# Pooling-layer projection phase: when and in what order the windowed-sum steps of the two channel blocks are queued

A Trainium2 kernel in Tile, reviewed for correctness before it was run.

## The reference

~~~python
import jax, jax.numpy as jnp
from jax import lax
import numpy as np
D_MODEL = 1024
BATCH = 1
SEQ = 2048
DEPTH = 2
GRID_W = 64
CTX_LEN = 256
N_MIXERS = 3
NORM_EPS = 1e-6
A_WIDTH = 2 * D_MODEL
A_CHUNK = 128
A_GROUPS = 8
B_WIDTH = 2 * D_MODEL
B_WINDOWS = (2, 4, 8, 16)
B_GROUP_W = B_WIDTH // len(B_WINDOWS)
C_HEAD_DIM = 64
C_Q_HEADS = D_MODEL // C_HEAD_DIM
C_KV_HEADS = C_Q_HEADS // 4
C_GROUP = C_Q_HEADS // C_KV_HEADS
C_QW = C_Q_HEADS * C_HEAD_DIM
C_KVW = C_KV_HEADS * C_HEAD_DIM
C_WINDOW = 128
C_BLOCK = 128
ROPE_THETA = 10000.0
kernel_name = 'hybrid_gmlp_pool_swa_prefix_dit'
def _rmsnorm(x, g):
    xf = x.astype(jnp.float32)
    y = xf * lax.rsqrt(jnp.mean(xf * xf, axis=-1, keepdims=True) + NORM_EPS)
    return (y * g.astype(jnp.float32)).astype(x.dtype)
def _layernorm(x, g, b):
    xf = x.astype(jnp.float32)
    mu = jnp.mean(xf, axis=-1, keepdims=True)
    var = jnp.mean(jnp.square(xf - mu), axis=-1, keepdims=True)
    y = (xf - mu) * lax.rsqrt(var + NORM_EPS) * g.astype(jnp.float32) + b.astype(jnp.float32)
    return y.astype(x.dtype)
def _chunk_gmlp(h, w_in, vn_g, vn_b, w_s, b_s, w_out):
    bn, L, _ = h.shape
    u, v, gate = jnp.split(h @ w_in, 3, axis=-1)
    u = jax.nn.gelu(u)
    v = _layernorm(jax.nn.gelu(v), vn_g, vn_b)
    vc = v.reshape(bn, L // A_CHUNK, A_CHUNK, A_GROUPS, A_WIDTH // A_GROUPS)
    s = jnp.einsum('gpq,bnqgc->bnpgc', w_s, vc) + b_s.T[None, None, :, :, None]
    y = u * s.reshape(bn, L, A_WIDTH)
    return (y * jax.nn.silu(gate)) @ w_out
def _centred_mean(p, w):
    bn, L, ch = p.shape
    cs = jnp.concatenate([jnp.zeros((bn, 1, ch), jnp.float32),
                          jnp.cumsum(p.astype(jnp.float32), axis=1)], axis=1)
    t = jnp.arange(L)
    lo = jnp.clip(t - w // 2, 0, L)
    hi = jnp.clip(t + w // 2, 0, L)
    cnt = (hi - lo).astype(jnp.float32)
    return ((cs[:, hi] - cs[:, lo]) / cnt[None, :, None]).astype(p.dtype)
def _multiscale_pool(h, w_in, w_grp, scale, w_out):
    p, gate = jnp.split(h @ w_in, 2, axis=-1)
    groups = jnp.split(p, len(B_WINDOWS), axis=-1)
    pooled = jnp.stack([_centred_mean(g, w) - g for g, w in zip(groups, B_WINDOWS)], axis=2)
    mixed = jnp.einsum('blgc,gcd->blgd', pooled, w_grp).reshape(h.shape[0], h.shape[1], B_WIDTH) * scale
    return (mixed * jax.nn.silu(gate)) @ w_out
def _axial_rope_tables(rows):
    row = jnp.repeat(jnp.arange(rows), GRID_W).astype(jnp.float32)
    col = jnp.tile(jnp.arange(GRID_W), rows).astype(jnp.float32)
    n_freq = C_HEAD_DIM // 4
    inv = ROPE_THETA ** (-jnp.arange(n_freq, dtype=jnp.float32) / n_freq)
    ang = jnp.concatenate([row[:, None] * inv, col[:, None] * inv], axis=-1)
    return jnp.cos(ang), jnp.sin(ang)
def _apply_rope(x, cos, sin):
    shp = (1, cos.shape[0]) + (1,) * (x.ndim - 3) + (cos.shape[1],)
    c = cos.reshape(shp)
    s = sin.reshape(shp)
    x1, x2 = jnp.split(x.astype(jnp.float32), 2, axis=-1)
    return jnp.concatenate([x1 * c - x2 * s, x2 * c + x1 * s], axis=-1).astype(x.dtype)
def _heads_q(t):
    return t.reshape(t.shape[:2] + (C_KV_HEADS, C_GROUP, C_HEAD_DIM))
def _heads_kv(t):
    return t.reshape(t.shape[:2] + (C_KV_HEADS, C_HEAD_DIM))
def _banded_attention(q, k, v, kc, vc, sink):
    bn, S = q.shape[:2]
    lc = kc.shape[1]
    nb = S // C_BLOCK
    span = C_BLOCK + 2 * C_WINDOW
    pad = ((0, 0), (C_WINDOW, C_WINDOW), (0, 0), (0, 0))
    kp = jnp.pad(k, pad)
    vp = jnp.pad(v, pad)
    scale = C_HEAD_DIM ** -0.5
    rel = jnp.arange(C_BLOCK)[:, None] + C_WINDOW - jnp.arange(span)[None, :]
    band = jnp.abs(rel) <= C_WINDOW
    sink_b = sink.astype(jnp.float32).reshape(C_KV_HEADS, C_GROUP)[None, :, :, None, None]
    neg = jnp.finfo(jnp.float32).min
    def one_block(n):
        start = n * C_BLOCK
        qb = lax.dynamic_slice_in_dim(q, start, C_BLOCK, axis=1)
        kb = lax.dynamic_slice_in_dim(kp, start, span, axis=1)
        vb = lax.dynamic_slice_in_dim(vp, start, span, axis=1)
        kpos = start - C_WINDOW + jnp.arange(span)
        valid = band & ((kpos >= 0) & (kpos < S))[None, :]
        s_loc = jnp.einsum('bqkgd,bskd->bkgqs', qb, kb).astype(jnp.float32) * scale
        s_loc = jnp.where(valid, s_loc, neg)
        s_ctx = jnp.einsum('bqkgd,bskd->bkgqs', qb, kc).astype(jnp.float32) * scale
        s_snk = jnp.broadcast_to(sink_b, s_loc.shape[:-1] + (1,))
        p = jax.nn.softmax(jnp.concatenate([s_loc, s_ctx, s_snk], axis=-1), axis=-1)
        p_loc = p[..., :span].astype(v.dtype)
        p_ctx = p[..., span:span + lc].astype(v.dtype)
        return (jnp.einsum('bkgqs,bskd->bqkgd', p_loc, vb)
                + jnp.einsum('bkgqs,bskd->bqkgd', p_ctx, vc))
    outs = lax.map(one_block, jnp.arange(nb))
    return jnp.moveaxis(outs, 0, 1).reshape(bn, S, C_QW)
def _context_attention(qc, kc, vc, sink):
    scale = C_HEAD_DIM ** -0.5
    s = jnp.einsum('bqkgd,bskd->bkgqs', qc, kc).astype(jnp.float32) * scale
    sink_b = sink.astype(jnp.float32).reshape(C_KV_HEADS, C_GROUP)[None, :, :, None, None]
    s = jnp.concatenate([s, jnp.broadcast_to(sink_b, s.shape[:-1] + (1,))], axis=-1)
    p = jax.nn.softmax(s, axis=-1)[..., :-1].astype(vc.dtype)
    o = jnp.einsum('bkgqs,bskd->bqkgd', p, vc)
    return o.reshape(qc.shape[0], qc.shape[1], C_QW)
def _n_of_kind(kind):
    return len(range(kind, DEPTH, N_MIXERS))
def setup_inputs(seed: int = 0) -> dict:
    key = jax.random.key(seed)
    ks = iter(jax.random.split(key, 32))
    nrm = lambda shape, s: jax.random.normal(next(ks), shape, jnp.float32) * s
    nA, nB, nC = _n_of_kind(0), _n_of_kind(1), _n_of_kind(2)
    D = D_MODEL
    return {
        'x': nrm((BATCH, SEQ, D), 1.0),
        'c': nrm((BATCH, D), 1.0),
        'ctx': nrm((BATCH, CTX_LEN, D), 1.0),
        'c_ctx': nrm((D,), 1.0),
        'ada_w': nrm((DEPTH, D, 3 * D), 0.5 * D ** -0.5),
        'ada_b': nrm((DEPTH, 3 * D), 0.02),
        'norm_g': 1.0 + nrm((DEPTH, D), 0.02),
        'final_g': 1.0 + nrm((D,), 0.02),
        'gmlp_w_in': nrm((nA, D, 3 * A_WIDTH), D ** -0.5),
        'gmlp_vnorm_g': 1.0 + nrm((nA, A_WIDTH), 0.02),
        'gmlp_vnorm_b': nrm((nA, A_WIDTH), 0.02),
        'gmlp_w_s': nrm((nA, A_GROUPS, A_CHUNK, A_CHUNK), A_CHUNK ** -0.5),
        'gmlp_b_s': 1.0 + nrm((nA, A_GROUPS, A_CHUNK), 0.02),
        'gmlp_w_out': nrm((nA, A_WIDTH, D), A_WIDTH ** -0.5),
        'pool_w_in': nrm((nB, D, 2 * B_WIDTH), D ** -0.5),
        'pool_w_grp': nrm((nB, len(B_WINDOWS), B_GROUP_W, B_GROUP_W), B_GROUP_W ** -0.5),
        'pool_scale': 1.0 + nrm((nB, B_WIDTH), 0.1),
        'pool_w_out': nrm((nB, B_WIDTH, D), B_WIDTH ** -0.5),
        'attn_w_in': nrm((nC, D, 2 * C_QW + 2 * C_KVW), D ** -0.5),
        'attn_sink': nrm((nC, C_Q_HEADS), 1.0),
        'attn_w_out': nrm((nC, C_QW, D), C_QW ** -0.5),
    }
def reference(x, c, ctx, c_ctx, ada_w, ada_b, norm_g, final_g,
              gmlp_w_in, gmlp_vnorm_g, gmlp_vnorm_b, gmlp_w_s, gmlp_b_s, gmlp_w_out,
              pool_w_in, pool_w_grp, pool_scale, pool_w_out,
              attn_w_in, attn_sink, attn_w_out):
    ROWS = x.shape[1] // GRID_W
    cos, sin = _axial_rope_tables(ROWS)
    cond_lat = jax.nn.silu(c.astype(jnp.float32))
    cond_ctx = jax.nn.silu(c_ctx.astype(jnp.float32))
    for i in range(DEPTH):
        kind = i % N_MIXERS
        j = i // N_MIXERS
        ctx_out = any(l % N_MIXERS == 2 for l in range(i + 1, DEPTH))
        ctx_in = ctx_out or kind == 2
        shift, scale, gate = jnp.split((cond_lat @ ada_w[i] + ada_b[i]).astype(x.dtype), 3, axis=-1)
        h = _rmsnorm(x, norm_g[i]) * (1 + scale[:, None]) + shift[:, None]
        if ctx_in:
            shift_c, scale_c, gate_c = jnp.split((cond_ctx @ ada_w[i] + ada_b[i]).astype(ctx.dtype), 3, axis=-1)
            hc = _rmsnorm(ctx, norm_g[i]) * (1 + scale_c) + shift_c
        if kind == 0:
            args = (gmlp_w_in[j], gmlp_vnorm_g[j], gmlp_vnorm_b[j], gmlp_w_s[j], gmlp_b_s[j], gmlp_w_out[j])
            y = _chunk_gmlp(h, *args)
            if ctx_out:
                yc = _chunk_gmlp(hc, *args)
        elif kind == 1:
            args = (pool_w_in[j], pool_w_grp[j], pool_scale[j], pool_w_out[j])
            y = _multiscale_pool(h, *args)
            if ctx_out:
                yc = _multiscale_pool(hc, *args)
        else:
            w_in = attn_w_in[j]
            q, k, v, g_att = jnp.split(h @ w_in, [C_QW, C_QW + C_KVW, C_QW + 2 * C_KVW], axis=-1)
            q = _apply_rope(_heads_q(q), cos, sin)
            k = _apply_rope(_heads_kv(k), cos, sin)
            v = _heads_kv(v)
            kc, vc = jnp.split(hc @ w_in[:, C_QW:C_QW + 2 * C_KVW], 2, axis=-1)
            kc = _heads_kv(kc)
            vc = _heads_kv(vc)
            o = _banded_attention(q, k, v, kc, vc, attn_sink[j])
            y = (o * jax.nn.silu(g_att)) @ attn_w_out[j]
            if ctx_out:
                qc = _heads_q(hc @ w_in[:, :C_QW])
                gc = hc @ w_in[:, C_QW + 2 * C_KVW:]
                yc = (_context_attention(qc, kc, vc, attn_sink[j]) * jax.nn.silu(gc)) @ attn_w_out[j]
        x = x + gate[:, None] * y
        if ctx_out:
            ctx = ctx + gate_c * yc
    return _rmsnorm(x, final_g)
_first_inputs = setup_inputs
def setup_inputs(seed=0):
    import zlib
    import numpy as np
    out = dict(_first_inputs(seed))
    spreads = {}
    factors = {'ada_b': 2.738,
     'norm_g': 6.745,
     'final_g': 2.871,
     'gmlp_vnorm_g': 8.0,
     'gmlp_vnorm_b': 8.0,
     'gmlp_b_s': 8.0,
     'pool_scale': 3.297}
    for name, (base, spread) in spreads.items():
        noise = np.random.default_rng([zlib.crc32(name.encode()), seed]).standard_normal(out[name].shape)
        drawn = base * np.exp(spread * noise) if base else spread * noise
        out[name] = __import__('jax').numpy.asarray(drawn.astype(out[name].dtype))
    for name, factor in factors.items():
        out[name] = (out[name] * factor).astype(out[name].dtype)
    return out
_narrow_inputs = setup_inputs
def setup_inputs(seed=0):
    out = dict(_narrow_inputs(seed))
    wider = {'final_g': 3.37, 'gmlp_vnorm_g': 4.19, 'gmlp_vnorm_b': 4.3, 'gmlp_b_s': 4.42}
    for name, times in wider.items():
        mean = out[name].mean()
        out[name] = (mean + times * (out[name] - mean)).astype(out[name].dtype)
    return out
_drawn_inputs = setup_inputs
def setup_inputs(seed=0):
    import zlib
    import numpy as np
    out = dict(_drawn_inputs(seed))
    spreads = {}
    factors = {}
    for name, (base, spread) in spreads.items():
        noise = np.random.default_rng([zlib.crc32(name.encode()), seed]).standard_normal(out[name].shape)
        drawn = base * np.exp(spread * noise) if base else spread * noise
        out[name] = __import__('jax').numpy.asarray(drawn.astype(out[name].dtype))
    for name, factor in factors.items():
        out[name] = (out[name] * factor).astype(out[name].dtype)
    return out
~~~

## The kernel before

This version deadlocked:

~~~text
DeadlockException: Deadlock detected!
Tile pc_14836 (needed by I-14838, InstMemset from kernel.py::795) is waiting for a slot of tag 'pc' (without tag= or offset=, a tile's tag is its name) of pool 'wk1' (bufs=3); all of that tag's slots are held by pc_14515, pc_14516, pc_14835.
Tile sw_14685 (needed by I-14686, InstTensorTensor from kernel.py::771) is waiting for a slot of tag 'sw' (without tag= or offset=, a tile's tag is its name) of pool 'wk1' (bufs=2); all of that tag's slots are held by sw_14638, sw_14660.
Tile whi_15497 (needed by I-15499, InstTensorCopy from kernel.py::84) is waiting for a slot of tag 'whi' (without tag= or offset=, a tile's tag is its name) of pool 'pair' (bufs=10); all of that tag's slots are held by whi_14840, whi_14860, whi_14879, whi_15101, whi_15149, whi_15169, whi_15188, whi_15410, whi_15458, whi_15478.
Tile raw_15552 (needed by I-15553, InstDMACopy from kernel.py::92) is waiting for a slot of tag 'raw' (without tag= or offset=, a tile's tag is its name) of pool 'raw' (bufs=4); all of that tag's slots are held by raw_15408, raw_15431, raw_15476, raw_15514.
If the tiles on a line above must be live at the same time, raise bufs= for their tag or give some of them another tag.
  line 926, in kernel: with _tile.TileContext(nc) as tc:
~~~

Parts that the change does not touch are left out, as marked.

~~~python
from collections import deque
from contextlib import ExitStack
from functools import partial
import numpy as np
import concourse.bass as bass
import concourse.tile as tile
from concourse import mybir
from concourse.masks import make_identity
from concourse._compat import with_exitstack
F32 = mybir.dt.float32
F32R = mybir.dt.float32r
AF = mybir.ActivationFunctionType
ALU = mybir.AluOpType
P = 128
D = 1024
L = 2048
KD = D // P
NC = 16
TB = 512
W2 = 2 * TB
WIN = (2, 4, 8, 16)
EPS = 1e-6
SMALL = (("c", KD), ("ada_b0", 24), ("ada_b1", 24), ("norm_g0", KD), ("norm_g1", KD),
         ("vn_g", NC), ("vn_b", NC), ("pool_scale", NC), ("final_g", KD))
NPAIR = 10
LAST = ((W2 - 8, 388), (W2 + 380, 388), (W2 + 768, 256))
class Stream:
    LEAD = 4
# ... lines 29 to 47 left out
def hybrid_kernel(ctx: ExitStack, tc: tile.TileContext, a: dict):
    nc = tc.nc
    cst = ctx.enter_context(tc.tile_pool(name="cst", bufs=1))
    big = ctx.enter_context(tc.tile_pool(name="big", bufs=1))
    pair_pool = ctx.enter_context(tc.tile_pool(name="pair", bufs=NPAIR))
    raw_pool = ctx.enter_context(tc.tile_pool(name="raw", bufs=4))
    sp = ctx.enter_context(tc.tile_pool(name="sp", bufs=2))
    ps = ctx.enter_context(tc.tile_pool(name="ps", bufs=8, space=bass.MemoryType.PSUM))
    dram = ctx.enter_context(tc.tile_pool(name="dram", bufs=1, space=bass.MemoryType.DRAM))
    wf_d = dram.tile([8, 2, P, 2, 4, P], F32, name="wf_d")
    t_d = dram.tile([2, 8, 2, P, W2], F32, name="t_d")
    x1_d = dram.tile([KD, P, L], F32, name="x1_d")
    x2_d = dram.tile([KD, P, W2], F32, name="x2_d")
    s_d = dram.tile([NC, P, L], F32, name="s_d")
    y_d = dram.tile([NC, P, L], F32, name="y_d")
    mx_d = dram.tile([NC, P, L], F32, name="mx_d")
    gs_d = dram.tile([NC, P, L], F32, name="gs_d")
    hs_d = dram.tile([4, 4, P, TB], F32, name="hs_d")
    bt_d = dram.tile([P, L], F32, name="bt_d")
    BIG = {"A": 6, "V": 4, "Q": 2, "X": 2}
    def bigtile(tag, dtype=F32R, name="big"):
        return big.tile([P, W2 * 2], dtype, name=name, tag=tag, bufs=BIG[tag])
    wk = None
    WK = {}
    def work(tag, width=512):
        return wk.tile([P, WK[tag][0]], F32, name=tag, tag=tag, bufs=WK[tag][1])[:, 0:width]
    def bank(name="ps"):
        return ps.tile([P, 512], F32, name=name, tag="ps")
# ... lines 76 to 82 left out
    def put(pair, src):
        nc.scalar.copy(pair[0], src)
        nc.vector.tensor_sub(pair[1], src, pair[0].bitcast(F32))
    side = deque()
    def do_side(n=1000):
        for _ in range(min(n, len(side))):
            side.popleft()()
    st = Stream()
    def st_load(dst, src):
# ... lines 92 to 95 left out
    def new_pair():
        return (pair_pool.tile([P, 512], F32R, name="whi", tag="whi"),
                pair_pool.tile([P, 512], F32R, name="wlo", tag="wlo"))
    def raw_tile():
        return raw_pool.tile([P, W2], F32, name="raw", tag="raw")
# ... lines 101 to 113 left out
    ORDER = (1, 2, 6, 5, 7, 3, 4)
# ... lines 115 to 163 left out
    def fusion_jobs(g):
        rhs, lhs = [], [[], []]
        for kh in range(2):
            for cc in range(4):
                if kh == 0 and cc % 2 == 0:
                    rhs += halves(lambda cc=cc: a["pool_grp"][g, cc // 2], 512 if g == 0 and cc == 0 else W2)
                lhs[kh].append(half_job(lambda kh=kh, cc=cc: a["pool_wpT"][g, cc, :, kh * 512:kh * 512 + 512]))
        return rhs, lhs
    def v_jobs():
# ... lines 173 to 235 left out
    FIRST = ((0, 508), (508, 508))
# ... lines 237 to 241 left out
    wk = l0_stack.enter_context(tc.tile_pool(name="wk0", bufs=1))
# ... lines 243 to 245 left out
    smalls = cst.tile([P, sum(w for _, w in SMALL)], F32, name="smalls")
    nc.gpsimd.dma_start(smalls, a["smalls"])
    small, o = {}, 0
    for name, w in SMALL:
# ... lines 250 to 254 left out
    ident = cst.tile([P, P], F32, name="ident")
    make_identity(nc, ident)
    ones = cst.tile([P, P], F32, name="ones")
    nc.gpsimd.memset(ones, 1.0)
    nhalf = cst.tile([P, 4], F32, name="nhalf")
    nc.gpsimd.memset(nhalf, -0.5)
    for t in (vg, vb, psc):
        nc.gpsimd.tensor_scalar_mul(t, t, 0.5)
    warm = bank("warm")
    for i in range(10):
        nc.tensor.matmul(warm[:, 0:P], ones, ones, start=True, stop=True)
    th8 = cst.tile([P, KD], F32, name="th8")
    nc.scalar.activation(th8, c_sb, AF.Tanh, scale=0.5)
    cond = cst.tile([P, KD], F32, name="cond")
    nc.vector.scalar_tensor_tensor(cond, th8, 1.0, c_sb, ALU.add, ALU.mult)
    nc.vector.tensor_scalar_mul(cond, cond, 0.5)
    mod = [cst.tile([P, 24], F32, name=f"mod{i}") for i in range(2)]
    acol = [cst.tile([P, KD], F32, name=f"acol{i}") for i in range(2)]
# ... lines 273 to 308 left out
    def rsqrt(out, v, tmp):
        pw, cols = v.shape
        power = nc.gpsimd.tensor_tensor(out, v, nhalf[:pw, 0:cols], ALU.pow).ins
        nc.vector.tensor_mul(tmp, out, out)
        nc.vector.tensor_mul(tmp, tmp, v)
# ... lines 314 to 316 left out
    class Rms:
# ... lines 318 to 328 left out
        def root(self):
# ... lines 330 to 335 left out
            msq = sp.tile([P, 4], F32, name="msq")
            self.r = sp.tile([P, 4], F32, name="r0")
            tmp = sp.tile([P, 4], F32, name="r1")
# ... lines 339 to 351 left out
        def spread(self, keep=False):
            n = self.n
            pr = bank("pr")
            for t, dg in enumerate(self.dg):
                w = min(P, n - t * P)
                nc.tensor.matmul(pr[:, t * P:t * P + w], ones[:w, :], dg, start=True, stop=True)
            if keep:
                self.out = pr[:, 0:n]
                return
            self.out = sp.tile([P, 512], F32, name="rrow", tag="rrow", bufs=2)[:, 0:n]
            nc.scalar.copy(self.out, pr[:, 0:n])
        def steps(self, row):
            def step(d):
                self.square(row(d), d == 0)
# ... lines 366 to 387 left out
    QN = {"A11": ("A", 0), "A12": ("A", 0), "A22": ("A", 0), "A21": ("Q", 0),
          "S1": ("V", 0), "S3": ("V", 0), "S2": ("Q", 0), "S4": ("X", 0)}
    class Rows:
# ... lines 391 to 448 left out
        def early_sums(self):
            def make(k):
# ... lines 451 to 460 left out
                for j, t in enumerate((h11, h22, h21, h12)):
                    nc.gpsimd.dma_start(hs_d[j, k], t)
            names = [(name, j, k) for j, name in enumerate(("S2", "S1", "S3", "S4")) for k in range(4)]
            def fetch(i):
# ... lines 465 to 474 left out
    NAME = {1: "A11", 6: "S2", 2: "A12", 7: "S3", 4: "A22", 5: "S1", 3: "S4"}
# ... lines 476 to 505 left out
    def fuse(g):
        rhs, lhs = jf[g]
        stores = []
        for kh in range(2):
            pf = [bank("pf") for _ in range(4)]
            for cc in range(4):
                x = st.get(rhs[cc])
                w = st.get(lhs[kh][cc])
                for k in range(4):
                    mm3(pf[k], part(w, every, slice(k * P, (k + 1) * P)), x, cc == 0, cc == 3)
                do_side(1 if g < 3 else 5)
            t = bigtile("QAVV"[g], F32, "fst")
            for kk in range(4):
                dst = t[:, kk * 512:kk * 512 + 512]
                nc.scalar.copy(dst, pf[kk])
                stores.append(partial(
                    nc.gpsimd.dma_start,
                    wf_d[(g % 2) * 4:(g % 2) * 4 + 4, kh, :, g // 2, kk, :].rearrange("j p n -> p j n"),
                    dst.rearrange("p (j n) -> p j n", j=4)))
        return stores
    def sum_quarters(m, c, q):
# ... lines 527 to 532 left out
        def sums():
# ... lines 534 to 538 left out
            for j in range(4):
                nc.gpsimd.dma_start(t_d[m, c, j // 2, :, (j % 2) * 512:(j % 2) * 512 + 512], box[j])
        return [fetch, sums]
    def paired(jobs):
# ... lines 543 to 551 left out
    ada = ada_steps(0, 0, 16, lambda: bigtile("V", F32, "araw"), lambda: bigtile("X", F32, "aacc"))
    rs = rms0[0].steps(row_start)
    rows = Rows(0, [src0(0), src0(1)], rms0)
    rest = lambda: None
    side.extend([ada[0], rs[0], rs[1], ada[1], rs[2], rest, ada[2], rs[3], rs[4], ada[3], rs[5], rest, ada[4], rs[6], rs[7], rest, ada[5],
                 rest, ada[6], rs[8], rest, ada[7], rs[9], rest, ada[8], rs[10], ada[9]] + rows.half_steps(0, xb))
    def late(f):
        with tc.issue_after(rms0[0].pow):
            f()
    for g in range(4):
        stores = fuse(g)
        side.extend(partial(late, f) for f in stores)
    do_side()
    def spatial_steps(first):
# ... lines 566 to 571 left out
        def make():
            bt, wsT = box
            bsb = raw_tile()
            load(bsb, a["b_s"].broadcast_to([P, 8 * P]))
            nc.gpsimd.tensor_scalar_mul(bsb, bsb, 0.5)
            for q in range(2):
                pw = bank("pw")
                nc.tensor.matmul(pw, ones, wsT[:, q * 512:q * 512 + 512], start=True, stop=True)
                for g in range(4 * q, 4 * q + 4):
                    for c in (2 * g, 2 * g + 1):
                        nc.vector.scalar_tensor_tensor(
                            bt[:, c * P:(c + 1) * P], pw[:, (g % 4) * P:(g % 4 + 1) * P], vb[:, c:c + 1],
                            bsb[:, g * P:(g + 1) * P], ALU.mult, ALU.add)
            nc.gpsimd.dma_start(bt_d, bt)
        return box, [fetch, make] if first else [fetch]
    def a_phase(b, rows, sgu):
# ... lines 588 to 591 left out
        bst = [sp.tile([P, 4, 6], F32, name="bst", tag="bst", bufs=4) for _ in range(4)]
        pace = (len(side) + 13) // 14
        for n in range(4):
            for t in range(4):
# ... lines 596 to 602 left out
                nc.vector.bn_stats(bst[t][:, n, :], v[t][:, n * 512:(n + 1) * 512])
                if n == 3:
                    mv = sp.tile([P, 2], F32, name="mv", tag="mv", bufs=2)
                    nc.vector.bn_aggr(mv, bst[t].rearrange("p a b -> p (a b)"))
                    ve = sp.tile([P, 1], F32, name="ve", tag="ve", bufs=2)
                    nc.vector.tensor_scalar_add(ve, mv[:, 1:2], EPS)
                    rs = sp.tile([P, 1], F32, name="rs", tag="rs", bufs=2)
                    rt = sp.tile([P, 1], F32, name="rt", tag="rt", bufs=2)
                    rsqrt(rs, ve, rt)
                    sh = sp.tile([P, 1], F32, name="sh", tag="sh", bufs=2)
                    nc.vector.tensor_scalar(sh, mv[:, 0:1], rs, -1.0, ALU.mult, ALU.mult)
                    nc.vector.tensor_scalar(v[t][:, 0:W2], v[t][:, 0:W2], mv[:, 0:1], rs, ALU.subtract, ALU.mult)
                    nc.scalar.activation(v[t][:, W2:2 * W2], v[t][:, W2:2 * W2], AF.Identity, bias=sh, scale=rs)
                do_side(pace)
        do_side()
        bt, wsT = sgu
        for c0 in (0, 8):
            pb = [bank("psp") for _ in range(8)]
            for ts in ((0, 1, 2), (3,)):
                for i, p in enumerate(pb):
                    c = c0 + i
                    for t in ts:
                        nc.tensor.matmul(p[:, t * P:(t + 1) * P], v[t][:, c * P:(c + 1) * P],
                                         wsT[:, (c // 2) * P:(c // 2 + 1) * P], start=True, stop=True)
                    if ts[0] == 3:
                        s = work("g")
                        nc.vector.scalar_tensor_tensor(
                            s.rearrange("p (t m) -> p t m", t=4), p.rearrange("p (t m) -> p t m", t=4), vg[:, c:c + 1],
                            bt[:, c * P:(c + 1) * P].rearrange("p (o m) -> p o m", o=1).broadcast_to([P, 4, P]),
                            ALU.mult, ALU.add)
                        eng = nc.gpsimd if i % 2 else nc.scalar
                        eng.dma_start(s_d[c, :, b * TB:(b + 1) * TB], s)
    def b_phase0(bb, rows, pace):
        st.ahead = 4
        pos = lambda c, j: (c + 8 * (j % 2), bb * W2 + (j // 2) * TB)
        for c in range(8):
            gu = [work("g") for _ in range(4)]
            u = unit(rows, jug[bb][c][0], gu, lambda j, o: nc.scalar.activation(gu[j], o, AF.Gelu_apprx_tanh))
            if c > 0:
                for pn in ORDER:
                    u(pn)
            gt = [work("g"), work("g"), None, work("g")]
            ss = {}
            for j in (0, 3, 1, 2):
                cc, t0 = pos(c, j)
                ss[j] = work("s")
                load(ss[j], s_d[cc, :, t0:t0 + TB])
            def gate(j, o):
                cc, t0 = pos(c, j)
                s, th = ss[j], work("th")
                nc.scalar.activation(th, o, AF.Tanh, scale=0.5)
                nc.vector.scalar_tensor_tensor(th, th, 1.0, o, ALU.add, ALU.mult)
                nc.vector.tensor_mul(s, s, gu[j])
                nc.vector.tensor_mul(s, s, th)
                nc.gpsimd.dma_start(y_d[cc, :, t0:t0 + TB], s)
            g = unit(rows, jug[bb][c][1], gt, gate)
            if c > 0:
                for pn in ORDER:
                    g(pn)
                continue
            for pns, n in ((ORDER[:2], pace), (ORDER[2:], 1)):
                for f in (u, g):
                    for pn in pns:
                        f(pn, n)
        do_side()
    def residual(d, x, po, gate, turns=True):
        g = gate[:, 16 + d:17 + d]
        if d % 2 == 0 or not turns:
            nc.vector.scalar_tensor_tensor(x, po, g, x, ALU.mult, ALU.add)
        else:
            t = work("th", x.shape[1])
            nc.scalar.activation(t, po, AF.Copy, scale=g)
            nc.vector.tensor_add(x, x, t)
    def c_phase(jobs, t0, n, x_src, gate, tag, store):
        st.ahead = 4
        po = []
        pace = (len(side) + NC - 5) // (NC - 4)
        def fetch(d):
            x = work("x" if d % 5 < 3 else tag, n)
            load(x, x_src[d, :, t0:t0 + n])
            return x
        row = ahead(KD, fetch, 4)
        for c2, (iy, *iw) in enumerate(jobs):
            for d in range(KD):
                if c2 == 0:
                    po.append(bank("po"))
                for j in range(2):
                    w, y = st.get(iw[d // 4][j]), st.get(iy[j])
                    mm3(po[d][:, 0:n], part(w, every, slice((d % 4) * P, (d % 4 + 1) * P)), y,
                        c2 + j == 0, c2 + j == NC // 2)
                if d % 4 == 3:
                    do_side(pace)
            if c2 == NC // 2 - 2:
                row(0)
        for d in range(KD):
            x = row(d)
            residual(d, x, po[d][:, 0:n], gate)
            nc.gpsimd.dma_start(store[d, :, t0:t0 + n], x)
    def c_phase0(b):
        c_phase(jc0[b], b * TB, TB, a["xT"], mod[0], "s", x1_d)
    tsum = [sum_quarters(1, c, lambda kh, c=c: a["p_wg"][c, kh]) for c in range(8)]
    tsum += [sum_quarters(0, c, partial(wf, c)) for c in range(8)]
    sgu, spatial = spatial_steps(True)
    rms, steps = fetched_rms(src0(1), TB, "ra", "x", 3)
    rms0.append(rms)
    side.extend(spatial[:1] + steps + rows.half_steps(1) + spatial[1:])
    do_side(2)
    a_phase(0, rows, sgu)
    early, sums = rows.early_sums()
    side.extend(early + ada_late(0, 16, 20))
    a_phase(1, rows, sgu)
    rms0 = []
    for b in (2, 3):
        rms, steps = fetched_rms(src0(b), TB, "ra", "x", 5)
        rms0.append(rms)
        side.extend(steps)
    side.extend(ada_late(1, 0, 4, 8))
    side.extendleft(reversed(sums))
    b_phase0(0, rows, 3)
    rows = Rows(0, [src0(2), src0(3)], rms0)
    side.extend(rows.half_steps(0) + paired(tsum[0:3]))
    c_phase0(0)
    sgu, spatial = spatial_steps(False)
    side.extend(spatial + rows.half_steps(1) + paired(tsum[3:6]))
    do_side(2)
    a_phase(2, rows, sgu)
    side.extend(paired(tsum[6:10]))
    a_phase(3, rows, sgu)
    side.extend(rows.sum_steps(lambda: work("g")) + paired(tsum[10:12]))
    c_phase0(1)
    rms1 = []
    for b in (0, 1):
        rms, steps = fetched_rms(src1(b), TB, "ra", "x", 8)
        rms1.append(rms)
        side.extend(steps)
    side.extend(ada_late(1, 12, 16, 20))
    b_phase0(1, rows, 1)
    side.extend(paired(tsum[12:16]))
    c_phase0(2)
    rows = Rows(1, [src1(0), src1(1)], rms1)
    side.extend(rows.sum_steps(lambda: work("g"), ("A11", "A12", "A22")))
    c_phase0(3)
    do_side()
    l0_stack.close()
    wk = ctx.enter_context(tc.tile_pool(name="wk1", bufs=1))
    WK.update(pc=(1048, 3), sw=(1048, 2), g=(512, 6), th=(512, 1), ra=(512, 1), x=(512, 3))
    keep = cst.tile([P, NC, 16], F32, name="keep")
    edge_l = cst.tile([P, 4, 8], F32, name="edge_l")
    edge_r = cst.tile([P, 4, 8], F32, name="edge_r")
    for i, w in enumerate(WIN):
        for t in range(w // 2):
            nc.gpsimd.memset(edge_l[:, i, t:t + 1], w / (t + w // 2))
        for t in range(w // 2 - 1):
            nc.gpsimd.memset(edge_r[:, i, t:t + 1], w / (w - 1 - t))
    def pool_steps(bb, c, pc):
        lo, no = (16, W2 - 8) if bb == 0 else (8, W2 + 8)
        gi = c // 4
        win = WIN[gi]
        box = [pc, 1, lo - win // 2 + 1, lo + no + win // 2 - 1]
        steps = []
        def add():
            cur, width, a0, a1 = box
            dst = work("sw", 1048)
            if width == 1:
                nc.vector.tensor_add(dst[:, a0:a1], cur[:, a0 - 1:a1 - 1], cur[:, a0:a1])
            else:
                hh = width // 2
                a0, a1 = a0 + hh, a1 - hh
                nc.vector.tensor_add(dst[:, a0:a1], cur[:, a0 - hh:a1 - hh], cur[:, a0 + hh:a1 + hh])
            box[:] = [dst, 2 * width, a0, a1]
        def last():
            cur = box[0]
            if bb == 0:
                nc.vector.tensor_mul(cur[:, lo:lo + win // 2], cur[:, lo:lo + win // 2], edge_l[:, gi, :win // 2])
            elif win > 2:
                e, m = lo + no, win // 2 - 1
                nc.vector.tensor_mul(cur[:, e - m:e], cur[:, e - m:e], edge_r[:, gi, :m])
            mx = cur[:, lo:lo + no]
            nc.vector.scalar_tensor_tensor(mx, mx, 1.0 / win, pc[:, lo:lo + no], ALU.mult, ALU.subtract)
            t0 = 0 if bb == 0 else W2 - 8
            nc.gpsimd.dma_start(mx_d[c, :, t0:t0 + no], mx)
        w = 1
        while w < win:
            steps.append(add)
            w *= 2
        return steps + [last]
    def b_phase1(bb, rows):
        st.ahead = 4
        for c in range(8):
            pcs = [work("pc", 1048) for _ in range(2)]
            for pc, cc in zip(pcs, (c, c + 8)):
                if bb == 0:
                    nc.gpsimd.memset(pc[:, 0:16], 0.0)
                else:
                    nc.gpsimd.tensor_copy(pc[:, 0:16], keep[:, cc, :])
                    nc.gpsimd.memset(pc[:, 1040:1048], 0.0)
            dest = [pcs[j % 2][:, 16 + (j // 2) * TB:16 + (j // 2) * TB + TB] for j in range(4)]
            def pooled(j, o):
                if j == 2:
                    nc.scalar.copy(dest[2], o)
                if j == 1 or j == 2:
                    i = j % 2
                    cc = c + 8 * i
                    if bb == 0:
                        nc.gpsimd.tensor_copy(keep[:, cc, :], pcs[i][:, 1024:1040])
                    side.extendleft(reversed(pool_steps(bb, cc, pcs[i])))
            u = unit(rows, jpg[bb][c][0], dest, pooled)
            for pn in ORDER:
                u(pn)
            gt = [work("g") for _ in range(4)]
            def gate(j, o):
                cc, t0 = c + 8 * (j % 2), bb * W2 + (j // 2) * TB
                th = work("th")
                nc.scalar.activation(th, o, AF.Tanh, scale=0.5)
                nc.vector.scalar_tensor_tensor(gt[j], th, 1.0, o, ALU.add, ALU.mult)
                nc.gpsimd.dma_start(gs_d[cc, :, t0:t0 + TB], gt[j])
            g = unit(rows, jpg[bb][c][1], gt, gate)
            for pn in ORDER:
                g(pn, 2)
        do_side()
    def final_out(rms, x, d, t0, n, eng):
        nc.vector.scalar_tensor_tensor(x, x, fg[:, d:d + 1], rms.out, ALU.mult, ALU.mult)
        eng.dma_start(a["out"][d, :, t0:t0 + n], x)
    b_phase1_side = []
    rms1 = []
    for b in (2, 3):
        rms, steps = fetched_rms(src1(b), TB, "ra", "x", 8)
        rms1.append(rms)
        b_phase1_side += steps
    side.extend(b_phase1_side)
    b_phase1(0, rows)
    rows = Rows(1, [src1(2), src1(3)], rms1)
    wide = []
    def half_wide():
        if not wide:
            t = work("pc", 1048)
            wide.extend((t[:, 524:524 + 512], t[:, 0:512]))
        return wide.pop()
    sums = rows.sum_steps(half_wide, ("A11", "A12", "A22"))
    side.extend(sums[:8])
    c_phase(jc1[0], *FIRST[0], x1_d, mod[1], "g", x2_d)
    side.extend(sums[8:])
    c_phase(jc1[1], *FIRST[1], x1_d, mod[1], "g", x2_d)
    def final_steps(t0, n):
        src = lambda d: x2_d[d, :, t0:t0 + n]
        rms, steps = fetched_rms(src, n, "ra", "x", 5)
        def fetch(d):
            x = work("x", n)
            load(x, src(d))
            return x
        row = ahead(KD, fetch)
        return steps + [(lambda d=d: final_out(rms, row(d), d, t0, n, nc.gpsimd)) for d in range(KD)]
    for s in FIRST:
        side.extend(final_steps(*s))
    b_phase1(1, rows)
    st.ahead = 4
    for j, (t0, n) in enumerate(LAST):
        iy, iw = jc2[j]
        tiles = [work(tag, 1048) for tag in ("pc", "pc", "pc", "sw")]
        xt = [tiles[d // 2][:, (d % 2) * n:(d % 2) * n + n] for d in range(KD)]
        rms = Rms(n, "ra", "x")
        last = j == len(LAST) - 1
        for dh in range(2):
            for d in range(4 * dh, 4 * dh + 4):
                nc.scalar.dma_start(xt[d], x1_d[d, :, t0:t0 + n])
            po = [bank("po") for _ in range(4)]
            for c in range(0, NC, 2):
                for i in range(4):
                    for cc in (c, c + 1):
                        mm3(po[i][:, 0:n], part(st.get(iw[dh][cc]), every, slice(i * P, (i + 1) * P)), st.get(iy[cc]),
                            cc == 0, cc == NC - 1)
                    if i % 2:
                        do_side(1)
            for i in range(4):
                d = 4 * dh + i
                residual(d, xt[d], po[i][:, 0:n], mod[1], not last)
                rms.square(xt[d], d == 0)
        do_side()
        engs = (nc.sync, nc.scalar) if last else (nc.gpsimd, nc.gpsimd)
        pause = [] if last else [lambda: None] * 3
        side.extend(pause + [rms.root] + pause + [rms.diagonals] + pause + [partial(rms.spread, last)]
                    + [partial(final_out, rms, xt[d], d, t0, n, engs[d % 2]) for d in range(KD)])
    do_side()
def _layouts(i):
    def cols(v):
        return v.reshape(-1, P).T
    w = i["gmlp_w_in"][0]
    pw = i["pool_w_in"][0]
    def quarters(m):
        return m.reshape(2, 4, P, 2, 8, P).transpose(4, 0, 2, 3, 1, 5).reshape(8, 2, P, W2)
    r = {
        "xT": i["x"][0].T.reshape(KD, P, L),
        "ada_w": i["ada_w"].reshape(2, KD, P, 3 * D),
        "g_wu": quarters(w[:, 0:2048]),
        "g_wv": w[:, 2048:4096].reshape(4, 2, P, 4, 512).transpose(3, 0, 2, 1, 4).reshape(4, 4, P, W2),
        "g_wg": quarters(w[:, 4096:6144]),
        "g_wo": i["gmlp_w_out"][0].reshape(NC, P, D),
        "w_sT": i["gmlp_w_s"][0].transpose(2, 0, 1).reshape(P, 8 * P),
        "b_s": i["gmlp_b_s"][0].reshape(1, 8 * P),
        "pool_wpT": pw[:, 0:2048].T.reshape(4, 4, P, W2),
        "pool_grp": i["pool_w_grp"][0].reshape(4, 2, 2, P, 512).transpose(0, 1, 3, 2, 4).reshape(4, 2, P, W2),
        "p_wg": quarters(pw[:, 2048:4096]),
        "p_wo": i["pool_w_out"][0].reshape(NC, P, D),
    }
    s = {"c": i["c"][0], "vn_g": i["gmlp_vnorm_g"][0], "vn_b": i["gmlp_vnorm_b"][0],
         "pool_scale": i["pool_scale"][0], "final_g": i["final_g"]}
    for j in range(2):
        s[f"ada_b{j}"], s[f"norm_g{j}"] = i["ada_b"][j], i["norm_g"][j]
    r["smalls"] = np.concatenate([cols(s[name]) for name, _ in SMALL], axis=1)
    return r
def kernel(**inputs):
    import numpy as _np
    import concourse.bacc as _bacc
    import concourse.tile as _tile
    from concourse import mybir as _mybir
    from concourse.bass_utils import run_bass_kernel_spmd as _run
    nc = _bacc.Bacc("TRN2", target_bir_lowering=False, num_devices=1, dynamic_dma_scratch_size=4096)
    arrays, aps = {}, {}
    for name, v in _layouts({k: _np.asarray(v) for k, v in inputs.items()}).items():
        v = _np.ascontiguousarray(v)
        arrays[f"in_{name}"] = v
        aps[name] = nc.dram_tensor(f"in_{name}", v.shape, _mybir.dt.from_np(v.dtype), kind="ExternalInput").ap()
    aps["out"] = nc.dram_tensor("out_0", (KD, P, L), F32, kind="ExternalOutput").ap()
    with _tile.TileContext(nc) as tc:
        hybrid_kernel(tc, aps)
    r = _run(nc, [arrays], core_ids=[0])
    out = r.results[0]["out_0"]
    return _np.ascontiguousarray(out.reshape(D, L).T)[None]
~~~

## The change

Each trip of `b_phase1` produces two 128-channel blocks of the pooling projection and smooths them with log-step window sums held in two `sw` slots. The change waits until the last output quarter is ready. It then queues one contiguous list on the side queue: all steps of block `c + 8`, then all steps of block `c`. Only one window-sum chain is then live at a time, so the existing three `pc` and two `sw` slots should be enough.

~~~diff
--- before.py
+++ after.py
@@ -799,14 +799,15 @@
             dest = [pcs[j % 2][:, 16 + (j // 2) * TB:16 + (j // 2) * TB + TB] for j in range(4)]
             def pooled(j, o):
                 if j == 2:
                     nc.scalar.copy(dest[2], o)
-                if j == 1 or j == 2:
-                    i = j % 2
-                    cc = c + 8 * i
-                    if bb == 0:
-                        nc.gpsimd.tensor_copy(keep[:, cc, :], pcs[i][:, 1024:1040])
-                    side.extendleft(reversed(pool_steps(bb, cc, pcs[i])))
+                    steps = []
+                    for i in (1, 0):
+                        cc = c + 8 * i
+                        if bb == 0:
+                            nc.gpsimd.tensor_copy(keep[:, cc, :], pcs[i][:, 1024:1040])
+                        steps += pool_steps(bb, cc, pcs[i])
+                    side.extendleft(reversed(steps))
             u = unit(rows, jpg[bb][c][0], dest, pooled)
             for pn in ORDER:
                 u(pn)
             gt = [work("g") for _ in range(4)]
~~~

## The check

The check is the build for the chip, then a run in the instruction-level simulator with its race detector on. The run must end, and the outputs must be finite and agree with the reference within bounds. The ways it can end:

A. it passes
B. a data race: two accesses to the same memory (SBUF, PSUM or DRAM) that nothing orders, a PSUM bank conflict among them
C. a semaphore race: a wait that different increments can meet, or an increment or clear that is not ordered with a wait and can change what the wait sees
D. deadlock or hang: instructions wait on each other for ever, whether the build finds the cycle, the simulator stops, or the run times out
E. NaN or inf turns up in an output or on the way
F. wrong values: finite, but they differ from the reference by more than the check allows
G. a read of memory that was never written or still holds another tile's data, or an access out of bounds
H. the build refuses the kernel: no space, an operand or instruction that the hardware rules do not allow, or a check of the builder such as low-precision accumulation
I. the chip stops the program with an error

## The review, before the run

**The old cycle.** `ORDER = (1, 2, 6, 5, 7, 3, 4)` looks like the Winograd form, which finishes quarters as j = 0, 3, 1, 2. `b_phase0` loads its rows in that same order. The old code pushed block `c + 8` at j = 1, ran one step, then pushed block `c` ahead of what remained.

For c >= 4 block `c` has window 4, so it makes two adds. The first chain held one `sw`, the second held one, and the second chain's next add needed a third. The report fits this: `sw_14685` waits on 14638 and 14660, about one product apart. For c < 4 block `c` has window 2 and one add, so it released its slot and those trips passed.

**`sw`, 2 slots, now.** For c >= 4 the list is 4 adds and `last`, then 2 adds and `last`, 8 steps in all. For c < 4 it is 3+1 and 1+1, 6 steps. Each `add` reads one `sw` tile at most and writes one, so two are live. The previous tile's final reader is traced before the slot is wanted again. The second chain's second add waits only for the first chain's `last` and its store to `mx_d`. No step of another chain comes between, because `side.extendleft(reversed(steps))` puts the whole list at the front.

**`pc`, 3 slots.** Trip c holds two tiles. Trip c+1 takes the third slot, and its second tile needs one release. The instruction ids (320 per trip, about 23 per product) suggest one `do_side` per product. `g(pn, 2)` over seven products then gives 14 steps, more than 8, so both blocks are normally finished before the next trip's memsets are traced. `do_side()` drains the rest at the end of the phase.

**Data readiness.** At j = 2, `dest[0]`, `dest[3]` and `dest[1]` have been produced, and `nc.scalar.copy(dest[2], o)` comes first in the callback. Both `keep` copies read columns 1024:1040 after quarters 2 and 3 are written. Tile orders these accesses by dependency. The new lines lie inside `if j == 2`, so each block is queued once per trip.

**Indices.** For bb = 0 and window 16, the first add reads columns 8..1038, and columns 0..1039 are written. The ranges shrink to 16..1031, exactly `lo:lo+no`. For bb = 1 the first add reads 0..1046; `keep`, `dest` and the memset of 1040:1048 cover all of it. Edge factors w/(t+w/2) and w/(w-1-t) match the clipped counts. Stores cover t 0..1015 and 1016..2047 without overlap.

**Later readers of `mx_d`.** The weight stream prefetches only a few jobs. Early jobs of `c_phase` should touch low channels, written trips earlier, and the phase ends with a drain. The small delay from j = 1 to j = 2 does not cross a trip.

**Other side work.** The RMS steps keep their relative order and use `ra`, `x` and `sp`, which pool steps do not touch. PSUM use by `unit` is unchanged.

**Code the old build never scheduled.** In the `LAST` loop each pass takes three `pc` and one `sw`, while the previous pass's `final_out` steps are still queued. The new loads wait, but matmuls and the older `final_out` steps do not depend on them and can be scheduled ahead. Sixteen side steps in the first half finish columns 0..3 of the previous pass, freeing two `pc` tiles before the matching residuals. The remaining waits are acyclic.

`half_wide` splits `pc` tiles into six halves for `sum_steps`. That body is not shown, but here prefetch beyond the slots likely only waits, unless a consumer depends on what waits, for example by allocating from the same tag.

**Least trusted place.** `sum_steps(half_wide, ...)` on three `pc` slots, because the earlier deadlock hid everything after it. Space and operand rules are untouched by the edit.

A 0.73, B 0.02, C 0.01, D 0.12, E 0.01, F 0.05, G 0.02, H 0.03, I 0.01

Forecast: A

## The result

The version read memory that it had not written, or went out of bounds.

~~~text
RuntimeError: Attempt to read data for sbuf tensor S4_3087 (id: 562) accessed memory that's uninitialized
~~~

## The repair

A later version passed the same check. Against the failing version:

~~~diff
--- before.py
+++ after.py
@@ -654,19 +654,19 @@
                 nc.vector.scalar_tensor_tensor(th, th, 1.0, o, ALU.add, ALU.mult)
                 nc.vector.tensor_mul(s, s, gu[j])
                 nc.vector.tensor_mul(s, s, th)
                 nc.gpsimd.dma_start(y_d[cc, :, t0:t0 + TB], s)
             g = unit(rows, jug[bb][c][1], gt, gate)
             if c > 0:
                 for pn in ORDER:
                     g(pn)
                 continue
-            for pns, n in ((ORDER[:2], pace), (ORDER[2:], 1)):
+            for pns, n in ((ORDER[:2], pace), (ORDER[2:], 2 if pace > 1 else 1)):
                 for f in (u, g):
                     for pn in pns:
                         f(pn, n)
         do_side()
     def residual(d, x, po, gate, turns=True):
         g = gate[:, 16 + d:17 + d]
         if d % 2 == 0 or not turns:
             nc.vector.scalar_tensor_tensor(x, po, g, x, ALU.mult, ALU.add)
         else:
~~~

## Why

**Not the edited lines.** The edit to `b_phase1` got the kernel past the deadlock. The build ended and the simulator ran far enough to read an `S4` tile. The fault was already in the file: `b_phase0` reads the quarter-sums of `early_sums` on a step count that comes out too small. The earlier build stopped in the scheduler, so it gave no simulator run that could have tested this.

**Who writes S4.** Before the first `b_phase0` call the code runs `side.extendleft(reversed(sums))`, so these steps are at the front of the queue. Their order comes from `for j, name in enumerate(("S2", "S1", "S3", "S4")) for k in range(4)`, which gives 16 entries. `S4` takes entries 13 to 16, so its last strip is the sixteenth.

**Who reads S4.** `NAME` has `3: "S4"`, so product 3 reads it. `ORDER` is `(1, 2, 6, 5, 7, 3, 4)`. In trip c = 0 the loop `for pns, n in ((ORDER[:2], pace), (ORDER[2:], 1)):` calls u(1), u(2), g(1), g(2), then u(6), u(5), u(7), u(3), u(4), then the remaining g products.

**The count.** Take one side step per entry and n steps per product, run after that product's matmuls.
- With pace 3, the first four calls run 4 × 3 = 12 steps: `S2` and `S1` are complete.
- u(6), u(5) and u(7) run one step each, 15 in all, fewer than the 16 entries: `S4` is incomplete.
- u(3) is then traced against an incomplete `S4`.

Tile derives dependencies from the order in which accesses are traced. A strip written after its reader gives that reader nothing to wait for; the late write is placed behind the read instead. The simulator therefore finds bytes of `S4` that are uninitialized. `S2`, `S1` and `S3` are complete before their first readers.

**The repair.** Its only change is `2 if pace > 1 else 1` for the second group. Before u(3) there are now 12 + 3 × 2 = 18 steps, more than 16. The last `S4` write is traced first, and Tile makes product 3 wait for it. This cures the order; it does not merely silence the check. It remains a matter of counts: nothing in the shown code makes product 3 demand that `S4` be finished.

The condition leaves `b_phase0(1, rows, 1)` at one step per product. That call's sums come from `rows.sum_steps` and were queued before `c_phase0(1)`. Since the later version passes with that call unchanged, the fault lies in `b_phase0(0, rows, 3)`. The `pooled` edit stays in the passing version and has nothing to do with it.

**Not settled.** The bodies of `unit` and of `fetch` in `early_sums` are not shown. Whether `do_side` runs before or after a product's matmuls, and whether the list has a few entries more than 16, is therefore open. If it runs before them, 16 steps precede the read in the failing version and 20 in the repaired one; the list would then need at least 17 steps to fail. The message does not say which strip, or which half of the pair, was read.

## On a chip

It would very probably do harm on a chip: product 3 of the first channel trip would multiply whatever bytes lay in the unwritten strip, and the wrong product would enter layer 0's output. This rests on the code and on Tile ordering accesses by trace order; no chip run is shown.

## The review in hindsight

The step that went wrong is "because the earlier deadlock hid everything after it". It assumes that code ahead of `b_phase1` had been proved by the earlier run. The traceback line `with _tile.TileContext(nc) as tc:` shows that the deadlock came while the schedule was being built, so nothing of that version had been simulated. Every phase needed the same distrust, layer 0 included.

Accordingly "Other side work" covered only the RMS steps and the PSUM use of `unit`, and `b_phase0` was used merely to confirm the quarter order. The printed lines allowed the missing count: 16 entries in `names`, `S4` last, 4 × 3 + 3 = 15 steps before the call for product 3, and `NAME` mapping 3 to `S4`. With `unit` and `fetch` left out this would not have been proof, but a shortfall, or at best no margin, deserved more than 0.02 for G.

The account of the `sw` and `pc` slots held up: the build got past the deadlock, and the passing version keeps those lines.

## What to carry to other kernels

A deadlock found while the kernel is built means that no instruction of that version has been simulated, so after its cure the code before the reported line is as unproved as the code after it. Where producers sit in a side queue drained n steps per product, count the steps run before each consumer and compare that with the position of the last producer it needs. Tile orders what is traced: a write traced after its reader becomes a later write, not something the reader waits for.
